# A change to a kernel

A Trainium2 kernel in Tile. Each change is traced through the code before it is run; then its result is given, and at the end why.

## The inputs

From the reference program:

~~~python
D_MODEL = 1024
BATCH = 1
SEQ = 1024
DEPTH = 1
GRID_W = 64
CTX_LEN = 256
SSD_HEADS = 16
SSD_HEAD_DIM = 64
SSD_INNER = SSD_HEADS * SSD_HEAD_DIM
SSD_GROUPS = 2
SSD_STATE = 128
SSD_CONV = 5
SSD_CHUNK = 128
SSD_XBC = SSD_INNER + 2 * SSD_GROUPS * SSD_STATE
SSD_COLS = SSD_XBC + 2 * SSD_HEADS
FFT_GROUPS = 4
FFT_GROUP_DIM = 128
FFT_WIDTH = FFT_GROUPS * FFT_GROUP_DIM
GMLP_GROUPS = 4
GMLP_GROUP_DIM = 128
GMLP_WIDTH = GMLP_GROUPS * GMLP_GROUP_DIM
GMLP_CHUNK = 128
N_BRANCH = 3
D_FF = 2816
FFN_CONV = 3
EPS = 1e-6
OFF_DT = SSD_XBC
OFF_Z = SSD_COLS
OFF_FFT = OFF_Z + SSD_INNER
OFF_GMLP = OFF_FFT + FFT_WIDTH
OFF_GATE = OFF_GMLP + 2 * GMLP_WIDTH
IN_COLS = OFF_GATE + N_BRANCH * D_MODEL
IN_SPLIT = (OFF_DT, OFF_Z, OFF_FFT, OFF_GMLP, OFF_GATE)
kernel_name = "hybrid_ssd_fnet_gmlp_convffn_dit"
_first_inputs = setup_inputs
_narrow_inputs = setup_inputs
~~~

The reference program's inputs, by name, type and shape:

~~~text
x: float32 [1, 1024, 1024]
c: float32 [1, 1024]
ctx: float32 [1, 256, 1024]
c_ctx: float32 [1024]
w_mod: float32 [1, 1024, 6144]
b_mod: float32 [1, 6144]
norm1_w: float32 [1, 1024]
w_in: float32 [1, 1024, 7200]
ssd_conv_w: float32 [1, 5, 1536]
ssd_conv_b: float32 [1, 1536]
ssd_a_log: float32 [1, 2, 16]
ssd_dt_bias: float32 [1, 2, 16]
ssd_d: float32 [1, 16]
ssd_norm_w: float32 [1, 1024]
gmlp_w_s: float32 [1, 4, 128, 128]
gmlp_b_s: float32 [1, 4, 128]
w_ssd_o: float32 [1, 1024, 1024]
w_fft_o: float32 [1, 512, 1024]
w_gmlp_o: float32 [1, 512, 1024]
w_out: float32 [1, 1024, 1024]
norm2_w: float32 [1, 1024]
ffn_w_up: float32 [1, 1024, 5632]
ffn_conv_w: float32 [1, 3, 5632]
ffn_conv_b: float32 [1, 5632]
ffn_w_down: float32 [1, 2816, 1024]
final_norm_w: float32 [1024]
~~~

## The kernel

This version passes the check below. Parts that the changes do not touch are left out, as marked.

~~~python
import math
from contextlib import ExitStack, nullcontext
import concourse.bass as bass
import concourse.tile as tile
from concourse import mybir
from concourse._compat import with_exitstack
F32 = mybir.dt.float32
F32R = mybir.dt.float32r
AF = mybir.ActivationFunctionType
ALU = mybir.AluOpType
AX = mybir.AxisListType
P = 128
D = 1024
KT = D // P
L = 1024
LC = 256
NH = 16
NCH = L // P
D_FF = 2816
NFF = D_FF // P
EPS = 1e-6
NE, NO = 258, 256
GELU_C = 2.0 * math.sqrt(2.0 / math.pi)
# ... lines 24 to 29 stand in the diff
    V, S, G, PE, SY = nc.vector, nc.scalar, nc.gpsimd, nc.tensor, nc.sync
    def pool(name, bufs=1, **kw):
        return tc.alloc_tile_pool(name=name, bufs=bufs, **kw)
    const = pool("const")
    wpool = pool("wpool", bufs=6)
    mpool = pool("mpool", bufs=2)
    hpool = pool("hpool", bufs=16)
    tpool = pool("tpool", bufs=2, side="right")
    pss = pool("pss", bufs=1, space=bass.MemoryType.PSUM)
    psm = pool("psm", bufs=2, space=bass.MemoryType.PSUM)
    dram = pool("dram", space=bass.MemoryType.DRAM)
    def ps_big(name):
        return psm.tile([P, 1024], F32, tag="mm", name=name)
    def ps_small(name, tag="c"):
        return pss.tile([P, 512], F32, tag=tag, name=name)
    def load(shape, src, name, p=None):
        t = (p or const).tile(shape, F32, name=name, tag=name)
        SY.dma_start(t, src)
        return t
    def bc(ap, shape):
        return ap.broadcast_to(shape)
    cvec = load([P, KT, 2], a["cvec"], "cvec")
    mkp = pool("mkp", side="right")
    sp = pool("sp", side="right")
    s2 = pool("s2", bufs=2, side="right")
    ddp = pool("ddp", side="right")
    ctxp = pool("ctxp", side="right")
    cst = load([P, 2, P], a["consts"][:, 0:2, :], "cst")
    ident, ones = cst[:, 0, :], cst[:, 1, :]
    xT = [mpool.tile([P, 4, L], F32, tag="m", name=f"xT{i}") for i in range(2)]
    for k in range(KT):
        SY.dma_start(xT[k // 4][:, k % 4, :], a["xT"][k])
    wm0 = []
    def load_mod(k):
        r = []
        for i in range(2):
            wm = hpool.tile([P, 4, 256], F32, tag="h", name=f"wm{k}{i}")
            SY.dma_start(wm, a["wmod0"][k, :, 4 * i:4 * i + 4, :])
            r.append(wm)
        wm0.append(r)
    bmod = load([P, 48], a["bmod"], "bmod")
    n1w = load([P, KT], a["n1w"], "n1w")
    load_mod(0)
    ctxT = [tpool.tile([P, 4, LC], F32, tag="acc", name=f"ctxT{i}") for i in range(2)]
    for i in range(2):
        SY.dma_start(ctxT[i], a["ctxT"][4 * i:4 * i + 4].rearrange("k p t -> p k t"))
    wraw = {}
    def wload(t):
        wraw[t] = wpool.tile([P, D], F32, tag="w", name=f"wx{t}r")
        SY.dma_start(wraw[t].rearrange("p (k c) -> p k c", k=KT), a["win"][T_XBC + t])
    wload(8)
    load_mod(1)
    wdr = ctxp.tile([P, KT, 32], F32, tag="tmp", name="wdr", bufs=2)
    SY.dma_start(wdr, a["wdt"])
    load_mod(2)
    wload(10)
    for k in range(3, KT):
        load_mod(k)
    cw = load([P, 12, 5], a["convw"], "convw")
    cb_ = load([P, 12], a["convb"], "convb")
    dtb = const.tile([P, 32], F32, name="dtb")
    SY.dma_start(dtb, a["dtbias"].partition_broadcast(P))
    aneg = const.tile([P, 32], F32, name="aneg")
    SY.dma_start(aneg, a["alog"].partition_broadcast(P))
    msk = load([P, 2, P], a["consts"][:, 2:4, :], "msk", mkp)
    mge, mle = msk[:, 0, :], msk[:, 1, :]
    expo = const.tile([P, 16], F32, name="expo")
    V.memset(expo, -0.5)
    sc_ = const.tile([P, KT, 2], F32, name="silc")
    S.activation(sc_, cvec, AF.Tanh, scale=0.5)
    V.scalar_tensor_tensor(sc_, sc_, 1.0, cvec, op0=ALU.add, op1=ALU.mult)
    V.tensor_scalar(sc_, sc_, 0.5, None, op0=ALU.mult)
    csp = const.tile([P, KT, 4], F32R, name="csp")
    S.activation(csp[:, :, 0:2], sc_, AF.Copy)
    V.tensor_tensor(csp[:, :, 2:4], sc_, csp.bitcast(F32)[:, :, 0:2], op=ALU.subtract)
    sel = const.tile([4, 2], F32, name="sel")
    V.tensor_tensor(sel, ident[0:4, 0:2], ident[0:4, 2:4], op=ALU.add)
    def late_consts():
        r = [load(sh, a[n], n) for sh, n in (([P, KT], "n2w"), ([P, KT], "nfw"), ([P, KT], "ssdd"), ([P, KT], "ssdn"),
                                             ([P, 44, 3], "fconvw"), ([P, 44], "fconvb"))]
        return r
    def wsplit(src, shape, name, lo_eng=None, raw=None):
# ... lines 112 to 119 left out
        S.activation(h, r, AF.Copy)
        (lo_eng or G).tensor_tensor(l, r, h.bitcast(F32), op=ALU.subtract)
# ... lines 122 to 126 left out
    def mm3(outs, w, xs, nk, start=True, stop=True, k0=0):
        wh, wl = w
        for k in range(nk):
            xh, xl = xs(k0 + k)
            st, sp = start and k == 0, stop and k == nk - 1
            for o, sl in outs:
                PE.matmul(o, wh[:, k, :], xh[:, sl], start=st, stop=False)
            for o, sl in outs:
                PE.matmul(o, wh[:, k, :], xl[:, sl], start=False, stop=False)
            for o, sl in outs:
                last_op["mm"] = PE.matmul(o, wl[:, k, :], xh[:, sl], start=False, stop=sp)
    def f32(t):
        return t.bitcast(F32)
    def halves(ps):
        return [(ps[:, 0:512], slice(0, 512)), (ps[:, 512:1024], slice(512, 1024))]
    def split(src, hi, lo, lo_eng=None):
        S.activation(hi, src, AF.Copy)
        return (lo_eng or G).tensor_tensor(lo, src, hi.bitcast(F32), op=ALU.subtract)
    last_op = {}
    def rstd_bcast(ss, n, dim, out, diag, tags, name, scale=1.0):
# ... lines 147 to 149 left out
        G.tensor_tensor(r_[:, 0:n], v_[:, 0:n], expo[:, 0:n], op=ALU.pow)
        for i, tg in enumerate(tags):
# ... lines 152 to 158 left out
            if out is not None:
                S.activation(out[:, 512 * i:512 * i + w_], ps[:, 0:w_], AF.Copy)
# ... lines 161 to 165 left out
    qx = [tpool.tile([P, L], F32, tag=("tmp", "zz")[i], name=f"qx{i}", bufs=1) for i in range(2)]
# ... lines 167 to 174 left out
    V.tensor_tensor(qx[0], qx[0], qx[1], op=ALU.add)
    tok_sums(psx, qx[0], NCH)
    ssx = psx[:, 0:NCH]
    rbx = tpool.tile([P, L], F32, tag="tmp", name="rbx", bufs=1)
    dgx = tpool.tile([P, L], F32, tag="zz", name="dgx", bufs=1)
# ... lines 180 to 189 left out
        V.tensor_tensor(qc[0][j], qc[0][j], qc[1][j], op=ALU.add)
    V.tensor_tensor(qc[0][0], qc[0][0], qc[0][1], op=ALU.add)
# ... lines 192 to 195 left out
    rbc = ctxp.tile([P, LC], F32, tag="acc", name="rbc", bufs=2)
# ... lines 197 to 203 left out
    def mod_rows(k):
        for i in range(2):
# ... lines 206 to 208 left out
            S.activation(wh, wm, AF.Copy)
            (G if i == 0 and k > 1 else V).tensor_tensor(wl, wm, f32(wh), op=ALU.subtract)
# ... lines 211 to 216 left out
    Hr = [dram.tile([P, L], F32, name=f"Hr{k}") for k in range(KT)]
# ... lines 218 to 220 left out
    for k in range(KT):
# ... lines 222 to 234 left out
        V.scalar_tensor_tensor(xk, xk, Al, rbx, op0=ALU.mult, op1=ALU.mult)
        last_op["hh"] = S.activation(hh[k], xk, AF.Identity, bias=shl)
        V.scalar_tensor_tensor(hl[k], xk, shl, f32(hh[k]), op0=ALU.add, op1=ALU.subtract)
        raws.append((k, xk, shl))
        ck = ctxT[k // 4][:, k % 4, :]
        V.scalar_tensor_tensor(ck, ck, Ac, rbc, op0=ALU.mult, op1=ALU.mult)
        S.activation(hch[:, k, :], ck, AF.Identity, bias=shc)
        last_op["h"] = V.scalar_tensor_tensor(hcl[:, k, :], ck, shc, f32(hch)[:, k, :],
                                              op0=ALU.add, op1=ALU.subtract)
    for k, xk, shl in raws:
        S.activation(xk, xk, AF.Identity, bias=shl)
# ... lines 246 to 248 left out
        V.tensor_scalar(cw, cw, 0.5, None, op0=ALU.mult)
        V.tensor_scalar(cb_, cb_, 0.5, None, op0=ALU.mult)
# ... lines 251 to 254 left out
    def conv5(ps, n, t, acc):
        S.activation(acc, ps, AF.Identity, bias=cb_[:, t:t + 1], scale=cw[:, t, 2:3])
        for j in (1, 3, 0, 4):
            o = j - 2
            lo, hi = max(0, -o), min(n, n - o)
            V.scalar_tensor_tensor(acc[:, lo:hi], ps[:, lo + o:hi + o], cw[:, t, j:j + 1], acc[:, lo:hi],
                                   op0=ALU.mult, op1=ALU.add)
    def silu_half(dst, acc, tmp):
        S.activation(tmp, acc, AF.Tanh)
        V.scalar_tensor_tensor(dst, tmp, 1.0, acc, op0=ALU.add, op1=ALU.mult)
    def dt_chain(src, n, pl, nm, keep):
# ... lines 266 to 276 left out
        S.activation(w, w, AF.Exp, scale=-1.0)
        V.tensor_scalar(r, w, 2.0, None, op0=ALU.add)
        V.reciprocal(r, r)
        V.tensor_tensor(w, w, r, op=ALU.mult)
        V.tensor_tensor(t2, w, w, op=ALU.mult)
# ... lines 282 to 284 left out
        V.scalar_tensor_tensor(q, q, 1.0, w, op0=ALU.add, op1=ALU.mult)
        V.tensor_scalar(u, u, 0.0, None, op0=ALU.max)
        dt = keep.tile(sh, F32, name="dt" + nm, tag="dt" + nm)
        V.scalar_tensor_tensor(dt, q, 2.0, u, op0=ALU.mult, op1=ALU.add)
        la = tl("la")
        V.tensor_tensor(la, dt, bc(aneg.unsqueeze(1), sh), op=ALU.mult)
# ... lines 291 to 303 left out
        V.tensor_tensor(wd, pt3, r, op=ALU.subtract)
        S.activation(wd, wd, AF.Exp)
        V.tensor_tensor(wd, wd, dt, op=ALU.mult)
        S.activation(et, pt3, AF.Exp)
        return dt, cum, wd, et, r
    Std = dram.tile([2, 2, P, 512], F32, name="Std")
    wdt = ctxp.tile([P, KT, 64], F32R, name="wdt")
    S.activation(wdt[:, :, 0:32], wdr, AF.Copy)
    G.tensor_tensor(wdt[:, :, 32:64], wdr, f32(wdt)[:, :, 0:32], op=ALU.subtract)
    def dt_mm(outs, xs):
        for k in range(KT):
            for q in range(2):
                for o, sl in outs:
                    PE.matmul(o, wdt[:, k, :], xs(k)[q][:, sl], start=k + q == 0, stop=k + q == KT)
    def ctx_dt():
        ps = ps_small("psdc", "y")
        dt_mm([(ps[0:64, 0:LC], slice(0, LC))], hc)
        s_ = ctxp.tile([64, LC], F32, tag="acc", name="dtc_s", bufs=2)
        S.activation(s_, ps[0:64, 0:LC], AF.Copy)
        _, _, wd, et, _ = dt_chain(s_, 2, ctxp, "c", ctxp)
        return wd, et
    def latent_dt():
        ps = [ps_small(f"psdl{q}", ("c", "c2")[q]) for q in range(2)]
        dt_mm([(ps[q][0:64, :], slice(512 * q, 512 * q + 512)) for q in range(2)], hx)
        s_ = tpool.tile([64, L], F32, tag="tmp", name="dt_s", bufs=1)
        for q in range(2):
            S.activation(s_[:, 512 * q:512 * q + 512], ps[q][0:64, :], AF.Copy)
        return dt_chain(s_, NCH, ddp, "l", sp)
    cm = []
    def ctx_post(t, ps):
        Xc, Bc = cm[0:2]
        acc_ = ctxp.tile([P, LC], F32, tag="acc", name=f"cacc{t}", bufs=2)
# ... lines 336 to 343 left out
        S.activation(dst, pv, AF.Copy)
    def ctx_tile(t, wt=None):
        wt = wt or win(T_XBC + t, f"wc{t}")
        ps = ps_small(f"psc{t}", ("y", "c")[t % 2])
        mm3([(ps[:, 0:LC], slice(0, LC))], wt, hc, KT)
        ctx_post(t, ps)
    def ctx_state(g):
        Xc, Bc, xws, st = cm
        for d_ in range(2):
# ... lines 353 to 355 left out
            for c in order:
# ... lines 357 to 361 left out
                pss_.append(p_)
# ... lines 363 to 366 left out
    Xd = [dram.tile([NCH, P, 512], F32, name=f"Xd{g}") for g in range(2)]
    Ud = [dram.tile([P, L], F32, name=f"Ud{g}") for g in range(4)]
    Fd = [dram.tile([P, L], F32, name=f"Fd{g}") for g in range(4)]
    yacc, scr = {}, {}
    def xbc_mm(t, ctx_too=False):
# ... lines 372 to 382 left out
        mm3([(pc[:, 0:LC], slice(0, LC))], wt, hc, KT)
        return ps, pc
    def xbc_post(t, ps, dst):
        ac = tpool.tile([P, L], F32, tag="acc", name=f"acc{t}")
        conv5(ps, L, t, ac)
        tm = tpool.tile([P, L], F32, tag="tmp", name=f"tmp{t}", bufs=1)
        silu_half(ac if dst is None else dst, ac, tm)
        return ac
    def tok_major(src, nm, dst, tags=("t", "t")):
        for i in range(2):
# ... lines 393 to 396 left out
            S.activation(dst[:, 4 * i:4 * i + 4, :], p_.rearrange("p (c x) -> p c x", c=4), AF.Copy)
    def f_tile(g):
# ... lines 399 to 401 left out
        f_ = tpool.tile([P, L], F32, tag="tmp", name=f"fs{g}", bufs=1)
        S.activation(f_, ps, AF.Copy)
# ... lines 404 to 407 left out
    def x_tile(g, i, ctx_too=False):
# ... lines 409 to 414 left out
        S.activation(y[:, i, :], ac, AF.Copy, scale=ssdd[:, t:t + 1])
        xt_ = tpool.tile([P, NCH, P], F32, tag="tmp", name=f"xt{t}", bufs=1)
# ... lines 417 to 459 left out
    def state_step(st, X, c, d_, g, Bt):
        o = d_ * 16 + g * 8
        xw = scr[d_, g][:, 512:1024].rearrange("p (h q) -> p h q", h=8)
        G.tensor_tensor(xw, X.rearrange("p (h q) -> p h q", h=8),
# ... lines 464 to 467 left out
        G.tensor_tensor(ns.rearrange("p (h q) -> p h q", h=8), st.rearrange("p (h q) -> p h q", h=8),
# ... lines 469 to 475 left out
    def ssd_group(g, BT, Bt, CT):
        st0 = []
        for d_ in range(2):
            st0.append(s2.tile([P, 512], F32, tag=f"st{d_}", name=f"st{d_}{g}i"))
            SY.dma_start(st0[d_], Std[d_, g])
        stf, stb = st0
        scr[0, g] = tpool.tile([P, L], F32, tag="zz", name=f"scr0{g}", bufs=1)
# ... lines 483 to 488 left out
        S.activation(cbr, pcb.rearrange("p (c q) -> p c q", c=NCH), AF.Copy)
        for c in range(NCH):
# ... lines 491 to 493 left out
            y_off(g, c, 0, stf, CT, G)
# ... lines 495 to 497 left out
            for hg in range(2):
                E = rload(c, 0, g, hg, "rf", "rf")
                rs = rload(c, 1, g, hg, "rs", "rs")
                Gm = s3.tile([P, 4, P], F32, tag="G", name=f"G{g}{c}{hg}")
                for h in range(4):
# ... lines 503 to 506 left out
                    S.activation(Gm[:, h, :], cbm[:, 0, :], AF.Copy, scale=dtl[:, c, f:f + 1])
                S.activation(E, E, AF.Exp)
                for h in range(4):
                    f = g * 8 + hg * 4 + 16 + h
                    S.activation(rs[:, h, :], cbm[:, 1, :], AF.Copy, scale=dtl[:, c, f:f + 1])
# ... lines 512 to 540 left out
    Rd = dram.tile([NCH, 32, P], F32, name="Rd")
# ... lines 542 to 546 left out
    S.activation(Rs_, psr[:, 0:2 * P].rearrange("p (i q) -> p i q", i=2), AF.Copy)
# ... lines 548 to 562 left out
        V.tensor_scalar(ssdn, ssdn, 0.5, None, op0=ALU.mult)
# ... lines 564 to 566 left out
    Sg = [[dram.tile([P, L], F32, name=f"Sg{b}{d}") for d in range(8)] for b in range(3)]
    Gm = [dram.tile([P, L], F32, name=f"Gm{g}") for g in range(4)]
    Uf = [dram.tile([P, NE + NO], F32, name=f"Uf{i}") for i in range(5)]
    psq = [ps_small("psq0", "t"), None]
    def gelu(ps, dst, nm):
        x2 = tpool.tile([P, L], F32, tag="acc", name="x2" + nm)
        S.activation(x2, ps, AF.Square)
        G.tensor_scalar(x2, x2, 0.044715, 1.0, op0=ALU.mult, op1=ALU.add)
        V.tensor_tensor(x2, x2, ps, op=ALU.mult)
        S.activation(x2, x2, AF.Tanh, scale=0.5 * GELU_C)
        V.scalar_tensor_tensor(dst, x2, 1.0, ps, op0=ALU.add, op1=ALU.mult)
    def u_tile(g):
# ... lines 579 to 581 left out
        u_ = tpool.tile([P, L], F32, tag="tmp", name=f"us{g}", bufs=1)
        gelu(ps, u_, f"u{g}")
        SY.dma_start(Ud[g], u_)
    def z_tile(g, i, qz):
# ... lines 586 to 589 left out
        th = tpool.tile([P, L], F32, tag="acc", name=f"th{t}")
        last_op["z"] = S.activation(th, ps, AF.Tanh, scale=0.5)
        V.scalar_tensor_tensor(th, th, 1.0, ps, op0=ALU.add, op1=ALU.mult)
        yv = yacc[g][:, i, :]
        V.tensor_tensor(yv, yv, th, op=ALU.mult)
# ... lines 595 to 597 left out
        q = tpool.tile([P, L], F32, tag="tmp", name=f"yq{t}", bufs=1)
        S.activation(q, yv, AF.Square)
        (G if i % 2 else V).tensor_tensor(qz, qz, q, op=ALU.add)
        if i == 3:
            tok_sums(psq[g], qz, NCH)
    def y_norm(g, tags):
        rb = tpool.tile([P, L], F32, tag="zz", name=f"rby{g}", bufs=1)
        dg = tpool.tile([P, L], F32, tag="tmp", name=f"dgy{g}", bufs=1)
# ... lines 606 to 619 left out
    gp = pool("gp", bufs=2, side="right")
# ... lines 621 to 624 left out
    for g in range(4):
        f_ = fp.tile([P, L], F32, name=f"fT{g}", tag="fT", bufs=2)
        SY.dma_start(f_, Fd[g])
        fT.append(f_)
    tabs = []
    for cs in range(2):
        tb = fp.tile([P, 4, NEO], F32, name=f"tab{cs}", tag="tab", bufs=2)
        SY.dma_start(tb, a["tabl"][cs].rearrange("l p k -> p l k"))
        tabs.append(tb)
    tp = fp.tile([P, 4, 2, 4, 64], F32, name="tp")
    tm_ = fp.tile([P, 4, 2, 4, 64], F32, name="tm")
    for g in range(4):
        psF = [ps_small(f"psF{g}{i}", ("c", "c2")[i]) for i in range(2)]
        for l_ in range(NCH):
            PE.matmul(psF[l_ // 4][:, (l_ % 4) * P:(l_ % 4 + 1) * P], fT[g][:, l_ * P:(l_ + 1) * P], tabc,
                      start=True, stop=True)
        c1 = fp.tile([P, 512], F32, name=f"c1{g}", tag="c1", bufs=2)
        S.activation(c1, psF[0], AF.Copy)
# ... lines 643 to 645 left out
        last_op["F"] = V.tensor_tensor(tm_[:, :, :, g, :], cv, pv, op=ALU.subtract)
    tpf = tp.rearrange("p l s g c -> p l (s g c)")
    tmf = tm_.rearrange("p l s g c -> p l (s g c)")
    for u in (0, 1, 4, 2, 3):
# ... lines 650 to 652 left out
        for par, (tt, c0, n) in enumerate(((tpf, 0, NE), (tmf, NE, NO))):
# ... lines 654 to 657 left out
            S.activation(uh[0:M, c0:c0 + n], ps[0:M, 0:n], AF.Copy)
        SY.dma_start(Uf[u][0:M], uh[0:M])
    fp.release()
    def v_front(g, tag="zz"):
        wsT = gp.tile([P, P], F32, name=f"wsT{g}", tag="wsT")
        SY.dma_start(wsT, a["wsT"][g])
        bsb = gp.tile([P, P], F32, name=f"bsb{g}", tag="bsb")
# ... lines 665 to 668 left out
        with tc.high_priority(offset=CRIT):
            if tag == "acc":
                v_ = tpool.tile([P, L], F32, tag=tag, name=f"vT{g}")
            else:
                v_ = tpool.tile([P, L], F32, tag=tag, name=f"vT{g}", bufs=1)
            gelu(ps, v_, f"v{g}")
        return g, v_, wsT, bsb
    def v_back(g, v_, wsT, bsb):
        vt = tpool.tile([P, NCH, P], F32, tag="tmp", name=f"vt{g}", bufs=1)
        with tc.high_priority(offset=CRIT):
            tok_major(v_, f"v{g}", vt)
            u_ = tpool.tile([P, L], F32, name=f"uT{g}", tag="acc")
# ... lines 681 to 690 left out
    for g in range(1, 4):
        v_back(*v)
        v = v_front(g, "acc" if g == 3 else "zz")
    psq[1] = ps_small("psq1", "c")
    qz = tpool.tile([P, L], F32, tag="zz", name="qz1", bufs=1)
# ... lines 696 to 699 left out
    gp.release()
    HB = 512
    HS = (slice(0, HB), slice(HB, L))
    ORDER = (1, 6, 5, 7, 2, 3, 4)
    wx = pool("wx", bufs=2, side="left")
    xp = pool("xp", bufs=12, side="left")
# ... lines 706 to 708 left out
    def ps4(name):
        return psb.tile([P, HB], F32, tag="m", name=name)
    bt_n = [0]
    def bt_pair(nm, in_x=None):
        i = bt_n[0] % 14
        bt_n[0] += 1
        p_, th_, tl_ = (xp, "x", "x") if (i < 6 if in_x is None else in_x) else (hpool, "h", "h")
        return (p_.tile([P, 2, HB], F32R, tag=th_, name="bh" + nm), p_.tile([P, 2, HB], F32R, tag=tl_, name="bl" + nm))
    def b_tiles(kh, nm, order=ORDER, in_x=None):
        B = {p: [] for p in ORDER}
        T = []
        for i, (p, k) in enumerate((p, k) for p in order for k in range(kh)):
            if i % 2 == 0:
                T.append(bt_pair(f"{nm}{i // 2}", None if in_x is None else p in in_x))
            h, l = T[-1]
            B[p].append((h[:, i % 2, :], l[:, i % 2, :]))
# ... lines 725 to 727 left out
    def build(src, kh, nm, e1=None, e2=None):
        B, T = b_tiles(kh, nm)
        np_ = kh // 2
        e1, e2 = e1 or V, e2 or V
        def put(p, kp, ap, eng):
            h, l = T[ORDER.index(p) * np_ + kp]
            split(ap, h, l, eng)
        def tt(tag, x, y, op, kp, n_):
            t = tpool.tile([P, 2, HB], F32, tag=tag, name=f"T{n_}{nm}{kp}", bufs=1)
            V.tensor_tensor(t, x, y, op=op)
            return t
        for kp in range(np_):
            b11, b12, b22 = src(0, kp, 0), src(0, kp, 1), src(1, kp, 1)
            put(1, kp, b11, e1)
            t1 = tt("tmp", b12, b11, ALU.subtract, kp, 1)
            put(5, kp, t1, e1)
            t2 = tt("zz", b22, t1, ALU.subtract, kp, 2)
            put(6, kp, t2, e2)
        for kp in range(np_):
            b11, b12, b21, b22 = src(0, kp, 0), src(0, kp, 1), src(1, kp, 0), src(1, kp, 1)
            put(2, kp, b21, e2)
            t3 = tt("tmp", b22, b12, ALU.subtract, kp, 3)
            put(7, kp, t3, e1)
            t4 = tt("zz", b21, b11, ALU.subtract, kp, 4)
            V.tensor_tensor(t4, t4, t3, op=ALU.subtract)
# ... lines 753 to 756 left out
    def weight_tools(src0, src1, kh, nm, on_v=()):
# ... lines 758 to 766 left out
        def put(p, ap):
            t = wpool.tile([P, 2, n], F32R, tag="w", name=f"w{p}{nm}")
            S.activation(t[:, 0, :], ap, AF.Copy)
            (V if p in on_v else G).tensor_tensor(t[:, 1, :], ap, f32(t)[:, 0, :], op=ALU.subtract)
# ... lines 771 to 779 left out
    def seven_weights(src0, src1, kh, nm, on_v):
        raw, s_, put = weight_tools(src0, src1, kh, nm, on_v)
        w = {}
        with tc.high_priority(offset=PRE):
# ... lines 784 to 788 left out
            s2_ = s_(2, s1_, a11, ALU.subtract)
# ... lines 790 to 792 left out
            w[7] = put(7, s_(3, a11, a21, ALU.subtract))
            w[4] = put(4, a22)
            w[3] = put(3, s_(4, a12, s2_, ALU.subtract, s2_))
        return w
    def keep(dst, ps):
        with tc.high_priority(offset=CRIT):
            S.activation(dst, ps, AF.Copy)
# ... lines 800 to 802 left out
    def unit_steps(src0, src1, kh, B, consume, nm, side=None, on_v=()):
# ... lines 804 to 810 left out
        p1 = s1p.tile([P, HB], F32, tag="p1", name="p1" + nm)
# ... lines 812 to 814 left out
        U = tpool.tile([P, L], F32, tag="acc", name="U" + nm)
# ... lines 816 to 838 left out
    def sum_steps(src0, src1, kh, B, consume, nm, on_v=()):
# ... lines 840 to 875 left out
    def last_two(args, first, on_v=()):
        st = []
        for src0, src1, kh, B, consume, nm in args:
            raw, s_, put = weight_tools(src0, src1, kh, nm + "a", on_v)
            with tc.high_priority(offset=PRE):
# ... lines 881 to 883 left out
                w = {1: put(1, a11)} if 1 in first else {6: put(6, s_(2, s1_, a11, ALU.subtract))}
                w7 = put(7, s_(3, a11, a21, ALU.subtract))
# ... lines 886 to 888 left out
            p1 = s1p.tile([P, HB], F32, tag="p1", name="p1" + nm)
            U = tpool.tile([P, L], F32, tag="acc", name="U" + nm)
# ... lines 891 to 903 left out
            st.append((Z, Y, p1, u2, u3))
        yield
        for (src0, src1, kh, B, consume, nm), (Z, Y, p1, u2, u3) in zip(args, st):
            raw, s_, put = weight_tools(src0, src1, kh, nm + "b", on_v)
            with tc.high_priority(offset=PRE):
# ... lines 909 to 913 left out
                s2_ = s_(2, s_(1, a21, a22, ALU.add), a11, ALU.subtract)
# ... lines 915 to 917 left out
                w3 = put(3, s_(4, a12, s2_, ALU.subtract, s2_))
# ... lines 919 to 967 left out
    def sum_by_halves(src0, src1, kh, B, consume, nm, on_v=()):
# ... lines 969 to 972 left out
        with tc.high_priority(offset=PRE):
# ... lines 974 to 977 left out
            s2_ = s_(2, s_(1, a21, a22, ALU.add), a11, ALU.subtract)
            w6 = put(6, s2_)
            w7 = put(7, s_(3, a11, a21, ALU.subtract))
# ... lines 981 to 995 left out
        with tc.high_priority(offset=PRE):
# ... lines 997 to 999 left out
            s2_ = s_(5, s1_, raw(11, 0, 0), ALU.subtract)
            V.tensor_tensor(s2_, raw(12, 0, 1), s2_, op=ALU.subtract)
# ... lines 1002 to 1011 left out
    xt = [(xp.tile([P, 2, HB], F32R, tag="x", name=f"tx{i}"), xp.tile([P, 2, HB], F32R, tag="x", name=f"ty{i}"))
          for i in range(6)]
    for k in range(4):
        lo, hi = HS
        for p, (hs_, kk) in ((1, (lo, k)), (2, (lo, k + 4)), (3, (hi, k + 4)), (4, (hi, k))):
            Bh[p].append((hh[kk][:, hs_], hl[kk][:, hs_]))
        for j, p in enumerate((6, 5, 7)):
            h, l = xt[2 * j + k // 2]
            Bh[p].append((h[:, k % 2, :], l[:, k % 2, :]))
    for k in range(4):
        def blk(q, kk, h):
            t = wx.tile([P, HB], F32, tag="rw", name=f"Hb{q}{k}", bufs=5)
            SY.dma_start(t, Hr[kk][:, HS[h]])
            return t
        def diff(q, x, y, o=None):
            o = o if o is not None else wx.tile([P, HB], F32, tag="ws", name=f"H{q}{k}", bufs=3)
            V.tensor_tensor(o, x, y, op=ALU.subtract)
# ... lines 1029 to 1031 left out
        split(t1, *Bh[5][k], G)
        t2 = diff(2, b22, t1)
        split(t2, *Bh[6][k], V)
        t3 = diff(3, b22, b12)
        split(t3, *Bh[7][k], G)
        b21 = blk(21, k + 4, 0)
        t4 = diff(4, b21, t2, s1p.tile([P, HB], F32, tag="p1", name=f"H4{k}") if k < 2 else b21)
        with tc.issue_after(last_op["z"].ins):
            split(t4, *Bh[4][k], V)
# ... lines 1041 to 1046 left out
    def load_gates(b, d):
        r = []
        for q in range(2):
            t = tpool.tile([P, L], F32, tag=("tmp", "zz")[q], name=f"sg{b}{d}{q}", bufs=1)
            SY.dma_start(t, Sg[b][d + 4 * q])
            r.append(t)
        return r
    mod2 = const.tile([P, 2, 4, KT], F32, name="mod2")
    def modulation():
        cr = tpool.tile([P, D], F32, tag="zz", name="crow", bufs=1)
        SY.dma_start(cr, a["crow"].partition_broadcast(P))
        ct = tpool.tile([P, D], F32, tag="tmp", name="ctanh", bufs=1)
        S.activation(ct, cr, AF.Tanh, scale=0.5)
# ... lines 1060 to 1092 left out
    V.scalar_tensor_tensor(A2, A2, 1.0, n2w, op0=ALU.add, op1=ALU.mult)
# ... lines 1094 to 1098 left out
    def mview(d, hs=slice(0, L)):
# ... lines 1100 to 1108 left out
    def wpair(src, nm, raw=None):
        if raw is None:
            raw = wx.tile([P, HB], F32, tag="rw", name=f"r{nm}", bufs=5)
            SY.dma_start(raw.rearrange("p (k c) -> p k c", c=P), src)
        t = wpool.tile([P, 2, HB], F32R, tag="w", name=f"p{nm}")
        S.activation(t[:, 0, :], raw, AF.Copy)
        G.tensor_tensor(t[:, 1, :], raw, f32(t)[:, 0, :], op=ALU.subtract)
        v = t.rearrange("p q (k c) -> p q k c", c=P)
        return v[:, 0], v[:, 1]
    def upack(nm, tag):
        ta = xp.tile([P, 3, NE], F32R, tag=tag, name=f"Ua{nm}")
        tb = xp.tile([P, 2 * NE + NO], F32R, tag=tag, name=f"Ub{nm}")
        t_ = xp.tile([P, 4, NO], F32R, tag=tag, name=f"Uc{nm}")
# ... lines 1122 to 1125 left out
    for u in range(5):
# ... lines 1127 to 1129 left out
        for par, (c0, n) in enumerate(((0, NE), (NE, NO))):
            split(r_[0:M, c0:c0 + n], Uh[par][u][0:M], Ul[par][u][0:M], V)
    w64 = hpool.tile([4, D], F32, name="w64", tag="h")
    SY.dma_start(w64, a["w64"])
    w64h = xp.tile([4, D], F32R, name="w64h", tag="x")
    w64l = xp.tile([4, D], F32R, name="w64l", tag="x")
    split(w64, w64h, w64l, V)
    PAIRS = (0, 4, 1, 5, 2, 6, 3, 7)
    for d in PAIRS:
        sg = tpool.tile([P, L], F32, tag="acc", name=f"sf{d}")
        SY.dma_start(sg, Sg[1][d])
        with tc.high_priority(offset=PRE):
# ... lines 1142 to 1145 left out
            V.tensor_tensor(we[:, 1], wr[:, 0], wr[:, 1], op=ALU.subtract)
            wh, wl = wpair(None, f"wfd{d}", we.rearrange("p a b c -> p (a b c)"))
        ds = slice(d * P, (d + 1) * P)
        pa = [ps4(f"pa{d}{i}") for i in range(2)]
        pb = [ps_small(f"pb{d}{i}", ("c", "c2")[i]) for i in range(2)]
        for par, n in enumerate((NE, NO)):
            o, q = [(pa[par][:, 0:n], slice(0, n))], [(pb[par][:, 0:n], slice(0, n))]
# ... lines 1153 to 1157 left out
        bs = xp.tile([P, NEO], F32, tag="x", name=f"bs{d}")
        S.activation(bs[:, 0:NE], pb[0][:, 0:NE], AF.Copy)
        S.activation(bs[:, NE:NEO], pb[1][:, 0:NO], AF.Copy)
        zz = xp.tile([P, L], F32, tag="x", name=f"zz{d}")
        V.tensor_tensor(zz[:, 0:513:2], pa[0][:, 0:257], bs[:, 0:257], op=ALU.subtract)
        V.tensor_tensor(zz[:, 1:512:2], pa[1][:, 0:256], bs[:, NE:NEO], op=ALU.subtract)
        V.tensor_tensor(zz[:, 1022:513:-2], pa[0][:, 1:256], bs[:, 1:256], op=ALU.add)
        V.tensor_tensor(zz[:, 1023:512:-2], pa[1][:, 0:256], bs[:, NE:NEO], op=ALU.add)
        V.tensor_tensor(zz, zz, sg, op=ALU.mult)
        G.tensor_tensor(mview(d), mview(d), zz, op=ALU.add)
    gh, gl = [], []
    for g in range(4):
        t = tpool.tile([P, L], F32, tag=("tmp", "zz")[g % 2], name=f"gm{g}", bufs=1)
        SY.dma_start(t, Gm[g])
        gh.append(hpool.tile([P, L], F32R, tag="h", name=f"gh{g}"))
        gl.append(hpool.tile([P, L], F32R, tag="h", name=f"gl{g}"))
        split(t, gh[g], gl[g], V)
    mh, ml = {}, {}
    for i, d in enumerate(PAIRS):
        sg = tpool.tile([P, L], F32, tag=("tmp", "zz")[i % 2], name=f"sg2{d}", bufs=1)
# ... lines 1178 to 1184 left out
        (G if i < 5 else V).tensor_tensor(mview(d), mview(d), sg, op=ALU.add)
        p_, th_, tl_ = (hpool, "h", "h") if d < 4 else (xp, "x", "x")
        mh[d] = p_.tile([P, L], F32R, tag=th_, name=f"mh{d}")
        ml[d] = p_.tile([P, L], F32R, tag=tl_, name=f"ml{d}")
        split(mview(d), mh[d], ml[d], V)
    xl = [mpool.tile([P, 4, L], F32, tag="m", name=f"xl{i}") for i in range(2)]
    Xs = [dram.tile([P, L], F32, name=f"Xs{d}") for d in range(8)]
    def xlv(d, hs=slice(0, L), t=None):
# ... lines 1193 to 1195 left out
    def add_sq(qa, xv, d, h, src, g_, nm, qt, direct, engs):
        last_op["V"] = V.scalar_tensor_tensor(xv, src, g_, xv, op0=ALU.mult, op1=ALU.add)
        if d < 2:
            S.activation(qa[:, d, :], xv, AF.Square)
            return []
        q = qt(f"q{nm}{d}{h}")
        last_op["S"] = S.activation(q, xv, AF.Square)
        if d in direct:
            return [q]
        last_op["G"] = engs[d % 2].tensor_tensor(qa[:, d % 2, :], qa[:, d % 2, :], q, op=ALU.add)
        return []
    def part_norm(qs, n, nm, tags, rb, dg):
        ps = ps_small("pn" + nm, tags[0])
        nt = n // P
        for i, q in enumerate(qs):
            tok_sums(ps, q, nt, nt * i)
        ss = const.tile([P, NCH], F32, name=f"ss{nm}", tag="ssy", bufs=2)
        V.tensor_reduce(ss[:, 0:nt], ps[:, 0:nt * len(qs)].rearrange("p (q t) -> p t q", t=nt), axis=AX.X, op=ALU.add)
        return rstd_bcast(ss[:, 0:nt], nt, float(D), rb, dg, (tags[1],), nm)
    B2, T2 = b_tiles(4, "h", (1, 2, 6, 5, 7, 3, 4), (1, 5, 7))
    def put2(p, kp, ap, eng):
        h, l = T2[p][kp]
        split(ap, h, l, eng)
    def pr(q, kp, h):
        return xl[q][:, 2 * kp:2 * kp + 2, HS[h]]
    def tt(tag, x, y, nm):
        t = tpool.tile([P, 2, HB], F32, tag=tag, name=nm, **({} if tag == "acc" else {"bufs": 1}))
        order.append(V.tensor_tensor(t, x, y, op=ALU.subtract))
        return t
    order = []
    def h2_norm(ks, hf, rb):
        for k in ks:
            xv = xlv(k, HS[hf])
            V.scalar_tensor_tensor(xv, xv, A2[:, k:k + 1], rb, op0=ALU.mult, op1=ALU.mult)
            S.activation(xv, xv, AF.Identity, bias=sh2[:, k:k + 1])
    def h2_first(hf):
        hs = HS[hf]
        qa = tpool.tile([P, 2, HB], F32, tag="tmp", name=f"qn{hf}", bufs=1)
        for d in range(8):
            with tc.high_priority(offset=PRE):
                wt = [wpair(a["wout"][d, :, 4 * q:4 * q + 4], f"wo{hf}{d}{q}") for q in range(2)]
            ps = ps4(f"pso{hf}{d}")
            for q in range(2):
                mm3([(ps, hs)], wt[q], lambda k: (mh[k], ml[k]), 4, start=q == 0, stop=q == 1, k0=4 * q)
            qs = add_sq(qa, xlv(d, hs), d, hf, ps, g1[:, d:d + 1], "n",
                        lambda n_: tpool.tile([P, HB], F32, tag="acc", name=n_), (7,), (V, V))
            SY.dma_start(Xs[d][:, hs], xlv(d, hs))
        rb = tpool.tile([P, HB], F32, tag="zz", name=f"rbn{hf}", bufs=1) if hf == 0 else None
        dg = tpool.tile([P, HB], F32, tag="acc", name=f"dgn{hf}")
        with tc.high_priority(offset=CHAIN):
            ps = part_norm([qa[:, 0], qa[:, 1]] + qs, HB, f"n{hf}", ("t", "y"), rb if hf == 0 else None, dg)
        return rb if hf == 0 else ps
    rb2 = h2_first(0)
    for q in range(2):
        for kp in range(2):
            h2_norm((4 * q + 2 * kp, 4 * q + 2 * kp + 1), 0, rb2)
            put2(1 + q, kp, pr(q, kp, 0), V)
    rb2 = h2_first(1)
    def h2_half():
        for q, p in ((1, 3), (0, 4)):
            for kp in range(2):
                h2_norm((4 * q + 2 * kp, 4 * q + 2 * kp + 1), 1, rb2)
                put2(p, kp, pr(q, kp, 1), V)
    def h2_rest():
        t2 = []
        for kp in range(2):
            t1 = tt(("tmp", "zz")[kp], pr(0, kp, 1), pr(0, kp, 0), f"hT1{kp}")
            t2.append(tt("acc", pr(1, kp, 1), t1, f"hT2{kp}"))
            put2(5, kp, t1, G)
            put2(6, kp, t2[kp], V)
        for kp in range(2):
            t3 = tt(("tmp", "zz")[kp], pr(1, kp, 1), pr(0, kp, 1), f"hT3{kp}")
            put2(7, kp, t3, G)
            V.tensor_tensor(t2[kp], pr(1, kp, 0), t2[kp], op=ALU.subtract)
            put2(4, kp, t2[kp], V)
    def conv3(ps, t, ac):
        S.activation(ac, ps, AF.Identity, bias=fcb[:, t:t + 1], scale=fcw[:, t, 1:2])
        p3, a3 = ps.rearrange("p (r w) -> p r w", w=64), ac.rearrange("p (r w) -> p r w", w=64)
        V.scalar_tensor_tensor(a3[:, :, 1:64], p3[:, :, 0:63], fcw[:, t, 0:1], a3[:, :, 1:64],
                               op0=ALU.mult, op1=ALU.add)
# ... lines 1276 to 1281 stand in the diff
            q, gt = j % 2, gts[j // 2]
            if r == 1:
                conv3(src, NFF + j, gt[:, 2 * q + h, :])
            else:
                if j < 2:
                    aas[j, h] = s1p.tile([P, HB], F32, tag="p1", name=f"aa{j}{h}")
                elif h == 0:
                    aa = tpool.tile([P, L], F32, tag="tmp", name=f"aa{j}", bufs=1)
                    aas[j, 0], aas[j, 1] = aa[:, HS[0]], aa[:, HS[1]]
                conv3(src, j, aas[j, h])
                S.activation(aas[j, h], aas[j, h], AF.Silu)
            if (j, h) in met:
                V.tensor_tensor(gt[:, 2 * q + h, :], gt[:, 2 * q + h, :], aas[j, h], op=ALU.mult)
            met.add((j, h))
        args = (a["wup"][j], a["wup"][NFF + j], 4, B2, consume, f"up{j}")
        if j >= NFF - 2:
            return args
        return plain_steps(*args, ((None,) * 4, (None, "c2", "t", "y"))[j]) if j < 2 else unit_steps(*args, on_v=(2, 3))
    def gate_tile(jp):
        gts[jp] = mpool.tile([P, 8, HB], F32, tag="m", name=f"gt{jp}")
    pre = [up_unit(j) for j in range(2)]
    gate_tile(0)
    next(pre[0])
    with tc.issue_after(last_op["PE"].ins):
        next(pre[0])
        next(pre[1])
    h2_half()
    next(pre[0])
    next(pre[1])
    next(pre[1])
    h2_rest()
    un[0] += un[0] % 2
    def gate_sums(jp):
        gt = gts[jp]
        if jp == NFF // 2 - 1:
            SY.dma_start(Gd[jp][:, 0:4, :], gt[:, 0:4, :])
            return
        V.tensor_tensor(gt[:, 4, :], gt[:, 1, :], gt[:, 0, :], op=ALU.subtract)
# ... lines 1320 to 1327 stand in the diff
            if j % 2 == 0:
                gate_tile(j // 2)
            yield up_unit(j)
    def with_sums(units):
        for j, u in enumerate(units, 2):
            def steps(j=j, u=u):
# ... lines 1334 to 1339 stand in the diff
    gate_tile(NFF // 2 - 1)
    for _ in last_two([up_unit(j) for j in (NFF - 2, NFF - 1)], (1, 5, 7), on_v=(2, 3)):
        pass
    gate_sums(NFF // 2 - 1)
    WHERE = {1: 0, 6: 5, 5: 4, 7: 6, 2: 2, 3: 3, 4: 7}
    j0 = 0
    for ci, kc in enumerate(FF_CHUNKS[:-1]):
        kh = kc // 2
        B = {p: [] for p in ORDER}
# ... lines 1349 to 1364 stand in the diff
                SY.dma_start(xlv(d, t=xf), Xs[d])
        def down_unit(d, halves):
            def consume(r, h, src):
                dd = d + 4 * r
                xv = xlv(dd, HS[h], xf)
                V.scalar_tensor_tensor(xv, src, g2[:, dd:dd + 1], xv, op0=ALU.mult, op1=ALU.add)
            args = (a["wdn"][d, :, j0:j0 + kc, :], a["wdn"][d + 4, :, j0:j0 + kc, :], kh, B, consume, f"d{ci}{d}")
            return (sum_by_halves if halves else sum_steps)(*args, on_v=(3, 4))
        if ci < len(FF_CHUNKS) - 2:
            run_units(down_unit(d, False) for d in range(4))
        else:
            tail = [down_unit(d, True) for d in range(4)]
        j0 += kc
    def hl_tile(src, shape, nm, eng):
        r = xp.tile(shape, F32, tag="x", name="r" + nm)
        SY.dma_start(r, src)
        h = xp.tile(shape, F32R, tag="x", name="h" + nm)
        l = xp.tile(shape, F32R, tag="x", name="l" + nm)
        split(r, h, l, eng)
        return h, l
    gx = [hl_tile(Gd[j0 // 2][:, 2 * q:2 * q + 2, :], [P, 2, HB], f"gx{q}", V) for q in range(2)]
    wd = [hl_tile(a["wdn"][4 * q:4 * q + 4, :, j0:, :].rearrange("d p k c -> p d k c"), [P, 4, 2, P], f"wd{q}", G)
          for q in range(2)]
    SEG = (slice(0, 512), slice(512, 768), slice(768, 1024))
    sums, rbf = {}, {}
    def last_products(i):
        hs = SEG[i]
        n = hs.stop - hs.start
        qa = xp.tile([P, 2, n], F32, tag="x", name=f"qf{i}")
        qs = []
        for d in range(8):
            ps = ps4(f"psf{i}{d}")[:, 0:n]
            wh, wl = (t[:, d % 4] for t in wd[d // 4])
            mm3([(ps, hs)], (wh, wl), lambda k: tuple(t.rearrange("p a b -> p (a b)") for t in gx[k]), 2)
            qs += add_sq(qa, xlv(d, hs, xf), d, i, ps, g2[:, d:d + 1], "f",
                         lambda n_: xp.tile([P, n], F32, tag="x", name=n_), ((7,), (6, 7), (4, 5, 6, 7))[i],
                         ((G, V), (G, G), (V, V))[i])
        sums[i] = [qa[:, 0], qa[:, 1]] + qs
    def last_norm(i):
        n = SEG[i].stop - SEG[i].start
        rb = xp.tile([P, n], F32, tag="x", name=f"rbf{i}")
        dg = xp.tile([P, n], F32, tag="x", name=f"dgf{i}")
        with tc.high_priority(offset=CHAIN):
            rbf[i] = (rb, part_norm(sums[i], n, f"f{i}", ("t", ("y", "c", "c2")[i]), None, dg))
    def last_out(i):
        rb, ps = rbf[i]
        hs = SEG[i]
        S.activation(rb, ps, AF.Copy)
        g0 = 4 if i == 0 else 6
        for k in (*range(g0, 8), *range(g0)):
            xv = xlv(k, hs, xf)
            if k >= g0:
                S.activation(xv, xv, AF.Copy, scale=nfw[:, k:k + 1])
                G.tensor_tensor(xv, xv, rb, op=ALU.mult)
            else:
                last_op["out"] = V.scalar_tensor_tensor(xv, xv, nfw[:, k:k + 1], ps, op0=ALU.mult, op1=ALU.mult)
            if k % 2:
                SY.dma_start(a["out"][k - 1:k + 1, :, hs].rearrange("k p t -> p k t"),
                             xf[k // 4][:, k % 4 - 1:k % 4 + 1, hs])
    def staggered(n):
        for i in range(n + len(tail) - 1):
            for q in range(n):
                if 0 <= i - q < len(tail):
                    next(tail[i - q])
    staggered(3)
    last_products(0)
    last_norm(0)
    staggered(2)
    last_out(0)
    with tc.issue_after(last_op["PE2"].ins):
        last_products(1)
    last_norm(1)
    last_products(2)
    with tc.issue_after(last_op["V"].ins), tc.issue_after(last_op["S"].ins):
        last_out(1)
    with tc.issue_after(last_op["out"].ins):
        last_norm(2)
    last_out(2)
    s1p.release()
    tpool.release()
    xp.release()
# ... lines 1446 to 1452 left out
    dram.release()
# ... lines 1454 to 1458 left out
def _tables():
# ... lines 1460 to 1467 left out
    l_ = np.arange(512)
    k_ = np.concatenate([np.arange(0, 513, 2), [512], np.arange(1, 512, 2)])
    ang = 2.0 * np.pi * (np.outer(l_, k_) % L) / L
# ... lines 1471 to 1475 left out
def prepare(i):
# ... lines 1477 to 1514 left out
    order, j0 = [], 0
    for kc in FF_CHUNKS:
        order += list(range(j0, j0 + kc, 2)) + list(range(j0 + 1, j0 + kc, 2))
        j0 += kc
    r["wdn"] = _blocks(i["ffn_w_down"][0], NFF)[:, :, order, :]
# ... lines 1520 to 1533 left out
~~~

## The check

Each version is built for the chip and then run in the instruction-level simulator with its race detector on. The run must end, and the outputs must be finite and agree with the reference within bounds. A version can fail by a data race, a semaphore race, a deadlock, NaN or inf, wrong values, a read of memory that it has not written, or a refusal by the build. The simulator fills memory that was never written with NaN and refuses most reads of bytes that still belong to an earlier tile. Tile gives a tile its slot at its first write; tiles of one tag take their slots in the order in which the code first writes them, while other ready work may be reordered; a deadlock over slots is found when the kernel is built.

## Change 1, to the kernel above

~~~diff
--- before.py
+++ after.py
@@ -24,6 +24,7 @@
 T_XBC, T_Z, T_F, T_U, T_V, T_G = 0, 12, 20, 24, 28, 32
 PRE, CRIT, CHAIN = 250, 200, 700
 FF_CHUNKS = (6, 6, 4, 4, 2)
+PARTS = (0, 1, 2, 6, 7, 8, 9)
 @with_exitstack
 def hybrid_block_kernel(ctx: ExitStack, tc: tile.TileContext, a, dbg=None):
     nc = tc.nc
@@ -1276,6 +1277,7 @@
         V.scalar_tensor_tensor(a3[:, :, 0:63], p3[:, :, 1:64], fcw[:, t, 2:3], a3[:, :, 0:63],
                                op0=ALU.mult, op1=ALU.add)
     Gd = [dram.tile([P, 8, HB], F32, name=f"Gd{i}") for i in range(NFF // 2)]
+    Gl = {i: dram.tile([P, 8, HB], F32, name=f"Gl{i}") for i in PARTS}
     gts, aas, met = {}, {}, set()
     def up_unit(j):
         def consume(r, h, src, spare):
@@ -1320,8 +1322,19 @@
         V.tensor_tensor(gt[:, 5, :], gt[:, 3, :], gt[:, 4, :], op=ALU.subtract)
         V.tensor_tensor(gt[:, 6, :], gt[:, 3, :], gt[:, 1, :], op=ALU.subtract)
         V.tensor_tensor(gt[:, 7, :], gt[:, 2, :], gt[:, 5, :], op=ALU.subtract)
+        if jp in PARTS:
+            return
         SY.dma_start(Gd[jp][:, 0, :], gt[:, 0, :])
         SY.dma_start(Gd[jp][:, 2:8, :], gt[:, 2:8, :])
+    def gate_parts(jp):
+        gt = gts[jp]
+        for s0, n in ((0, 1), (2, 2), (4, 2), (6, 2)):
+            sl = slice(s0, s0 + n)
+            h_ = tpool.tile([P, 2, HB], F32R, tag="acc", name=f"gp{jp}{s0}")
+            S.activation(h_[:, 0:n, :], gt[:, sl, :], AF.Copy)
+            V.tensor_tensor(gt.bitcast(F32R)[:, sl, :], gt[:, sl, :], f32(h_)[:, 0:n, :], op=ALU.subtract)
+            SY.dma_start(Gd[jp][:, sl, :], f32(h_)[:, 0:n, :])
+            SY.dma_start(Gl[jp][:, sl, :], gt[:, sl, :])
     gate_sums(0)
     def up_stage():
         for j in range(2, NFF - 2):
@@ -1334,6 +1347,8 @@
                 for n_, _ in enumerate(u):
                     if n_ == 2 and j % 2:
                         gate_sums(j // 2)
+                    if n_ == 2 and j % 2 == 0 and j // 2 - 1 in PARTS:
+                        gate_parts(j // 2 - 1)
                     yield
             yield steps()
     run_units(with_sums(up_stage()))
@@ -1349,16 +1364,22 @@
         seq = [(p, k) for p in ORDER for k in range(kh)]
         for i in range(0, len(seq), 2):
             m = min(2, len(seq) - i)
-            r = xp.tile([P, 2, HB], F32, tag="x", name=f"gr{ci}{i}")
-            for q in range(m):
-                p, k = seq[i + q]
-                SY.dma_start(r[:, q, :], Gd[j0 // 2 + k][:, WHERE[p], :])
+            parts = j0 // 2 in PARTS
+            r = None if parts else xp.tile([P, 2, HB], F32, tag="x", name=f"gr{ci}{i}")
             p_, th_, tl_ = (xp, "x", "x") if i < 8 and ci < 3 else (hpool, "h", "h")
             h_ = p_.tile([P, 2, HB], F32R, tag=th_, name=f"gh{ci}{i}")
             l_ = p_.tile([P, 2, HB], F32R, tag=tl_, name=f"gl{ci}{i}")
             for q in range(m):
-                B[seq[i + q][0]].append((h_[:, q, :], l_[:, q, :]))
-            split(r[:, 0:m, :], h_[:, 0:m, :], l_[:, 0:m, :], G if i % 6 == 4 else V)
+                p, k = seq[i + q]
+                B[p].append((h_[:, q, :], l_[:, q, :]))
+                jk, w = j0 // 2 + k, WHERE[p]
+                if parts:
+                    SY.dma_start(f32(h_)[:, q, :], Gd[jk][:, w, :])
+                    SY.dma_start(f32(l_)[:, q, :], Gl[jk][:, w, :])
+                else:
+                    SY.dma_start(r[:, q, :], Gd[jk][:, w, :])
+            if not parts:
+                split(r[:, 0:m, :], h_[:, 0:m, :], l_[:, 0:m, :], G if i % 6 == 4 else V)
         if ci == 0:
             xf = [mpool.tile([P, 4, L], F32, tag="m", name=f"xf{i}") for i in range(2)]
             for d in (0, 4, 1, 5, 2, 6, 3, 7):
~~~

### Trace

1. The hunks, in order.
 - The constant `PARTS = (0, 1, 2, 6, 7, 8, 9)` is added.
 - `Gl` adds seven DRAM tiles [P, 8, HB], beside the eleven of `Gd`.
 - `gate_sums(jp)` now returns before its two stores into `Gd[jp]` when `jp in PARTS`.
 - `gate_parts(jp)` is new. It takes tpool tag "acc" tiles [P, 2, HB] F32R, runs on ScalarE and VectorE, rewrites `gt` in place, and stores to `Gd[jp]` and `Gl[jp]`.
 - `with_sums` gains a call of `gate_parts(j // 2 - 1)` for even j at `n_ == 2`.
 - The chunk loop loads `h_` and `l_` straight from `Gd` and `Gl` when `j0 // 2 in PARTS`. Otherwise it keeps `r` and `split`.

2. Which chunks take the new path? `FF_CHUNKS = (6, 6, 4, 4, 2)` and the loop runs over `FF_CHUNKS[:-1]`, with j0 = 0, 6, 12, 16 and kh = 3, 3, 2, 2. The pairs `j0 // 2 + k` are {0,1,2}, {3,4,5}, {6,7}, {8,9}. The test looks only at the first of each: 0 yes, 3 no, 6 yes, 8 yes. All members of {0,1,2}, {6,7} and {8,9} are in `PARTS`, and none of {3,4,5} is. The test on the first member therefore stands for the whole chunk. Pair 10 is loaded by `gx` from `Gd[j0 // 2]` with j0 = 20, slots 0 to 3, and `gate_sums(10)` stores 0:4 before reaching the new return.

3. Do the slots stored match the slots read? `gate_parts` runs over (0,1), (2,2), (4,2), (6,2), which are slots 0, 2, 3, 4, 5, 6, 7. `WHERE` has values 0, 5, 4, 6, 2, 3, 7. The set is the same and slot 1 is not read. The old stores also left slot 1 out.

4. Is the split in `gate_parts` right? `S.activation(h_[:, 0:n, :], gt[:, sl, :], AF.Copy)` rounds to F32R. Then `V.tensor_tensor` takes gt minus that value and writes through `gt.bitcast(F32R)` over the same elements. The output coincides with the first input element for element, and `tensor_tensor` has no 2-port mode, so the half-shifted overlap hazard of that mode does not arise. The ScalarE read of gt precedes the overwrite, because the subtraction also reads `h_`. Both operands are in SBUF, [P, n, 512] on each side. The sums in slots 4 to 7 were already formed in `gate_sums`, so overwriting slots 0 to 3 spoils none of them.

5. Can the DMAs carry these dtypes? Stores go F32 view to F32 tile, and loads go `Gd` F32 to `f32(h_)` F32. The Trainium skill's DMA page says that a float32r destination always casts and that a cast needs the GpSimd queue. The `f32(...)` views keep every SyncE transfer a plain copy of bits already rounded. Whether some build check wants a rounding producer for an F32R matmul operand, the Trainium skill does not say. That leaves some doubt, though no printed line makes it a failure.

6. When is `gate_parts` called? `up_stage` runs `for j in range(2, NFF - 2)` with NFF = 22, so j = 2 to 19, and `enumerate(units, 2)` gives the same j.
 - First trips: j = 2 calls `gate_parts(0)`. j = 3 calls `gate_sums(1)`. j = 4 calls `gate_parts(1)`.
 - Middle: j = 8 gives 3, which is not in `PARTS`, and `gate_sums(3)` at j = 7 stored it whole. j = 14 calls `gate_parts(6)`.
 - Last: j = 16 calls `gate_parts(7)`, j = 17 calls `gate_sums(8)`, j = 18 calls `gate_parts(8)`, and j = 19 calls `gate_sums(9)`.
 The even values end at 18, so the calls cover pairs 0, 1, 2, 6, 7 and 8.

7. Who writes pair 9? `gate_parts(9)` would need j = 20, which the range does not give. After `run_units(...)` the printed lines are `gate_tile(NFF // 2 - 1)`, the `last_two` loop and `gate_sums(NFF // 2 - 1)`. These concern pair 10 only. Could `gate_sums(9)` still store it? It reaches `if jp in PARTS: return` with 9 in the tuple, ahead of both stores. The left-out ranges sit in helpers and are untouched by this diff. The region from the `Gd` declaration to the down projection is printed, and `Gl` is a name this change creates. So `Gl[9]` has no writer, and `Gd[9]` has lost its only stores.

8. Who reads pair 9? The chunk with ci = 3 and j0 = 16 has `parts` true and kh = 2. Its `seq` begins (1,0), (1,1). At i = 0, q = 1 the index `jk` is 9, so `SY.dma_start(f32(h_)[:, q, :], Gd[jk][:, w, :])` reads `Gd[9]` slot 0, and the next line reads `Gl[9]` slot 0. All seven products do the same with k = 1. The tiles read have no first write anywhere, so they never even received a slot. If such a read were let through, the bytes would be the NaN fill, which would flow through the matmuls into `xf` and `out`.

9. Remaining places. The mpool "m" tag has two slots. `gate_tile(jp + 1)` comes at j = 2jp + 2 beside the live `gts[jp]`, and `gate_tile(jp + 2)` comes at j = 2jp + 4, after `gate_parts(jp)` in unit 2jp + 2 if `run_units` overlaps units little. The body of `run_units` is left out. The "acc" tag also has two slots, shared with the `U` tiles. Each `h_` is 2 × 512 × 4 = 4096 bytes, the size of `U`, so the slot does not grow. The interleaving with `U` lies in omitted lines, and no cycle can be shown.

10. Weighing. The missing `gate_parts(9)` is certain on every schedule: a read of two DRAM tiles that nothing wrote. NaN in the result would only be its consequence further on. The F32R producer question and slot pressure on "acc" are possible but unshown. The forecast is a failure by reading never-written memory, at the loads of `Gd[9]` and `Gl[9]` for chunk 3.

Verdict before the run: it reads memory that it has not written, or goes out of bounds (chance of passing: 3 in 100).

### Result

The version produced NaN or inf.

~~~text
NonfiniteError: Gd9_9464 has 65536 nan elements, 100%
~~~

## Trying a fix

Step 7 found this fault: the message's `Gd9` is the tile that no line stores, and its 65536 NaN elements are one [128, 512] slot read by step 8's loads. A repair can supply `gate_parts(9)` after `gate_sums(9)` and before the chunk loads, which fills `Gl[9]` too.

~~~diff
--- before.py
+++ after.py
@@ -1353,4 +1353,5 @@
             yield steps()
     run_units(with_sums(up_stage()))
+    gate_parts(NFF // 2 - 2)
     gate_tile(NFF // 2 - 1)
     for _ in last_two([up_unit(j) for j in (NFF - 2, NFF - 1)], (1, 5, 7), on_v=(2, 3)):
~~~

`NFF // 2 - 2` is 9, so both DRAM tiles of pair 9 get slots 0 and 2 to 7 before chunk 3 reads them. The four "acc" tiles come before the `U` tiles of `last_two`, and tile `gts[9]` still holds its slot. A new risk is a slot cycle in left-out lines, and wrong values hidden behind the NaN could show. Both look unlikely, since the other pairs already use the same path. Chance of passing: 88 in 100.

The patched version passed the check.

The run confirms that the missing call was the fault, and the left-out lines raise no slot cycle that the check sees; a chip did not run the patched version. The patch cures the fault and keeps the whole change. "the other pairs already use the same path" holds only for the six others in `PARTS`. The call does not test `PARTS`: with 9 taken out, `Gl[9]` would be a missing key.

## Why change 1 failed

The deciding rule comes from the check's description: the simulator fills memory that was never written with NaN. In the passing kernel the two `Gd[jp]` stores in `gate_sums` covered every pair up to 9, and `split` made both parts after the load, so no second tile had to be filled. A chip would be harmed too: the failing code never delivers pair 9's products to those tiles, whatever bytes they hold.

The trace in hindsight. The forecast was right about the fault, though it ranked the symptom wrongly. Steps 6 to 8 decided it: no j = 20, no store for pair 9, and the reads at jk = 9.

Step 4: "overwriting slots 0 to 3" is loose. `gate_parts` overwrites slots 0 and 2 to 7 and leaves slot 1 alone; the conclusion about the sums stands.

Step 6: "stored it whole" is false. `gate_sums(3)` stores slots 0 and 2 to 7, seven of eight.

Step 7: "The left-out ranges sit in helpers" is false. Lines 1446 to 1452, between `xp.release()` and `dram.release()`, are in the kernel body. The finding stands, since the diff changes none of the left-out lines and `Gl` is a new name.

Step 8: "they never even received a slot" does not follow from the missing write, and the tile has its bytes all the same. The message names `Gd9_9464`, with 65536 elements read from it.

Step 10 and the verdict named the right read but the wrong kind of failure. The check reported NaN found in `Gd9` itself, before any output was compared.

The patched version settles the doubts of steps 5 and 9 for the builder and simulator: the F32R loads and the slots of "acc" and "m" are accepted there. Step 9 rested on left-out lines.

To carry over. When a store moves from a step that runs for every index into one that lags behind it, run the loop to its last index and check that every item, the last ones included, still gets its delayed call, in the loop or after it, before its data is read.
